# Hybrid attention layer: differential heads, sparse latent heads, gated Strassen output projection

A Trainium2 kernel in Tile, and a series of changes to it. Each change is traced through the code, then its result is given.

The kernel projects a normalised input into gates, index scores, keys, queries and values, runs eight differential heads (`head_a`) and eight top-k latent heads (`head_b`), and multiplies the gated result by `wo` with a seven-product Strassen-style scheme for each `p`. Weights stream through the list `units`: `load_to` stages a unit by DMA in a tag chosen by `ring` (`qk` for the first eight), `split_to` divides it on ScalarE and VectorE into high and low F32R parts (`wh`, `wl`, three slots each; the last four units go to `hh` and `hl` tags), and `use` hands the next unit to the TensorE matmuls. Which weight a matmul gets therefore depends only on the order of `units` and of the `use` calls. Most SBUF tags are reused from phase to phase, and Tile orders the reuse: a new tile of a tag gets its slot at its first write, once an earlier tile of the tag has had its last read. `flags["limit"]` holds back all but the first two units of the final products until the heads are traced.

## The inputs

The reference program's inputs, by name, type and shape:

~~~text
x: float32 [1, 512, 2048]
norm_pre_g: float32 [1, 2048]
w_in: float32 [1, 2048, 8528]
lambda_q1: float32 [1, 64]
lambda_k1: float32 [1, 64]
lambda_q2: float32 [1, 64]
lambda_k2: float32 [1, 64]
subln_g: float32 [1, 128]
kv_norm_g: float32 [1, 256]
idx_k_norm_g: float32 [1, 64]
w_uv: float32 [1, 8, 256, 128]
rel_bias: float32 [32, 16]
w_out: float32 [1, 2048, 2048]
norm_post_g: float32 [1, 2048]
~~~

## The kernel

This version passes the check below.

~~~python
import math
import numpy as np
from concourse import bass, mybir
from concourse.masks import make_identity
F32 = mybir.dt.float32
F32R = mybir.dt.float32r
AF = mybir.ActivationFunctionType
OP = mybir.AluOpType
PSUM = bass.MemoryType.PSUM
DRAM = bass.MemoryType.DRAM
T = 512
D = 2048
KT = 16
H = 8
EPS = 1e-6
NB = 32
MAXD = 128
BIG = 3.4028234663852886e38
TOPK = 128
LEAD = 600
CUTS = ((0, 1), (1, 3), (3, 6), (6, 9), (9, 12), (12, 14), (14, 16))
CK = 336
def hybrid_layer(tc, xT, xn, wck, wT, wva, wuv, wo, vecs, gpost, lams, relb, oneh, out):
    nc = tc.nc
    from contextlib import ExitStack
    with ExitStack() as st:
        S = st.enter_context(tc.tile_pool(name="s", bufs=1))
        P = st.enter_context(tc.tile_pool(name="p", bufs=1, space=PSUM))
        DR = st.enter_context(tc.tile_pool(name="d", bufs=1, space=DRAM))
        def proj_bank():
            return P.tile([128, 512], F32, name="pj", bufs=3)
        def lg_bank():
            return P.tile([128, 512], F32, name="lg", bufs=2)
        def tr_bank():
            return P.tile([128, 512], F32, name="tr", bufs=2)
        def av_bank():
            return P.tile([128, 512], F32, name="av", bufs=1)
        def tmp(name="tq", bufs=2):
            return S.tile([128, 512], F32, name=name, bufs=bufs)
        def bcast(ap, n):
            return bass.AP(tensor=ap.tensor, offset=ap.offset, ap=[[0, 128], [1, n]])
        units = []
        def unit(ap, shape):
            units.append((ap, shape))
        for a, b in CUTS:
            unit(wck[:, a * CK:b * CK], (b - a, CK))
        for u in [8] + [x for m in range(8) for x in (m, 9 + m)] + list(range(17, 24)):
            for hf in range(2):
                unit(wT[u, hf], (8, 128))
        nxt = 24
        for p in range(2):
            for kq in range(8):
                unit(wva[p, kq], (2, 512))
        for _ in range(16):
            for hf in range(2):
                unit(wT[nxt, hf], (8, 128))
            nxt += 1
        for pr in range(4):
            unit(wuv[pr], (2, 256))
            for _ in range(4):
                for hf in range(2):
                    unit(wT[nxt, hf], (8, 128))
                nxt += 1
        plain = len(units)
        B11, B12, B21, B22, T1, T2, T3, T4 = range(8)
        tw = {(p, f, u): DR.tile([128, 1024], F32, name=f"tw{p}{f}{u}")
              for p in range(2) for f in (T1, T2, T3, T4) for u in range(4)}
        ORDER = [[(B11, u) for u in range(4)] + [(f, u) for f in (T4, B21) for u in range(3)] + [(T4, 3), (B21, 3)]
                 + [(f, u) for f in (T1, T2, T3, B22) for u in range(4)],
                 [(f, u) for f in (B11, T2, T3, T4, T1, B22, B21) for u in range(4)]]
        for p in range(2):
            for f, u in ORDER[p]:
                unit(wo[p, f, u] if f < 4 else tw[p, f, u], (2, 512))
        stage, ready, flags = {}, {}, {"begin": None, "limit": plain + 2}
        pos = {"load": 0, "split": 0, "use": 0}
        def lead():
            b = flags["begin"]
            return 0 if b is None else max(0, min(LEAD, tc.cur_priority - b))
        ring = [("wf", 2)] * 2
        def load_to(n):
            while pos["load"] < min(n, len(units), flags["limit"]):
                i = pos["load"]
                ap, shp = units[i]
                c = shp[0] * shp[1]
                if flags["begin"] is None:
                    nm, bf = "qk", 4
                else:
                    nm, bf = ring[0]
                    ring.append(ring.pop(0))
                with tc.high_priority(lead()):
                    if nm == "e":
                        stage[i] = [S.tile([128, 512], F32, name=nm, bufs=bf) for _ in range(2)]
                    else:
                        stage[i] = [S.tile([128, 1024], F32, name=nm, bufs=bf)[:, :c]]
                    m = c // len(stage[i])
                    for q, t in enumerate(stage[i]):
                        nc.sync.dma_start(t, ap[:, q * m:(q + 1) * m] if m < c else ap)
                pos["load"] += 1
        def combine(p, u):
            def add(dst, src):
                nc.gpsimd.dma_start(tw[p, dst, u], wo[p, src, u] if src < 4 else tw[p, src, u], accum_op=OP.add,
                                    max_dma_last_dim=1024)
            for dst, src in ((T1, B11), (T3, B12), (T2, B11), (T4, B21)):
                nc.gpsimd.dma_start(tw[p, dst, u], wo[p, src, u])
            add(T1, B12)
            add(T3, B22)
            yield
            add(T2, T3)
            add(T4, T2)
            yield
        def split_to(n):
            while pos["split"] < min(n, len(units), flags["limit"]):
                i = pos["split"]
                load_to(i + 1)
                nk, n1 = units[i][1]
                t = stage.pop(i)
                if i < len(units) - 4:
                    w = [S.tile([128, 1024], F32R, name=nm, bufs=3) for nm in ("wh", "wl")]
                    w = [[x[:, :nk * n1]] for x in w]
                else:
                    k0 = 2 * (i - len(units) + 4)
                    w = [[S.tile([128, 512], F32R, name=f"{nm}{k0 + k}") for k in range(2)] for nm in ("hh", "hl")]
                m = nk * n1 // max(len(w[0]), len(t))
                def pieces(tiles):
                    return [x[:, o:o + m] for x in tiles for o in range(0, x.shape[1], m)]
                with tc.high_priority(lead()):
                    for src, x, y in zip(pieces(t), pieces(w[0]), pieces(w[1])):
                        nc.scalar.copy(x, src)
                        nc.vector.tensor_tensor(y, src, x.bitcast(F32), op=OP.subtract)
                per = nk // len(w[0])
                ready[i] = [[x[k // per][:, k % per * n1:(k % per + 1) * n1] for k in range(nk)] for x in w]
                pos["split"] += 1
        def use(ahead=3):
            i = pos["use"]
            pos["use"] += 1
            if ahead:
                load_to(i + ahead + (3 if i >= plain else 1))
                split_to(i + ahead)
            return ready.pop(i)
        warm = S.tile([128, 1], F32, name="warm")
        nc.vector.memset(warm, 0.0)
        nc.scalar.activation(warm, warm, AF.Silu)
        idle = S.tile([128, 256], F32, name="pt2a")
        nc.vector.memset(idle, 0.0)
        pre = av_bank()
        for _ in range(4):
            nc.tensor.matmul(pre[:, :256], idle[:, :128], idle, start=True, stop=True)
        onec = S.tile([128, 1], F32, name="onec")
        nc.vector.memset(onec, 1.0)
        ident = S.tile([128, 128], F32, name="ident")
        make_identity(nc, ident)
        gp = S.tile([128, KT + 4], F32, name="gp")
        kg, ig = gp[:, KT:KT + 2], gp[:64, KT + 3:KT + 4]
        xts, hh, hl = [], [], []
        ckp = [lg_bank(), lg_bank(), proj_bank()]
        def triple(ps, a, b, x, y, k):
            nc.tensor.matmul(ps, a, x, start=(k == 0), stop=False)
            nc.tensor.matmul(ps, a, y, start=False, stop=False)
            nc.tensor.matmul(ps, b, x, start=False, stop=(k == KT - 1))
        for n, (ka, kb) in enumerate(CUTS):
            for k in range(ka, kb):
                t = S.tile([128, 512], F32, name=f"go{k}")
                nc.sync.dma_start(t, xT[k])
                xts.append(t)
                if k == 0:
                    nc.sync.dma_start(gp, vecs)
                    load_to(1)
                if k + 1 < KT and k + 1 == kb - 1:
                    load_to(n + 2)
            for k in range(ka, kb):
                a = S.tile([128, 512], F32R, name=f"hh{k}")
                b = S.tile([128, 512], F32R, name=f"hl{k}")
                nc.scalar.activation(a, xts[k], AF.Copy, scale=gp[:, k:k + 1])
                nc.vector.scalar_tensor_tensor(b, xts[k], gp[:, k:k + 1], a.bitcast(F32),
                                               op0=OP.mult, op1=OP.subtract)
                hh.append(a)
                hl.append(b)
            split_to(n + 1)
            wh, wl = use(0)
            for k in range(ka, kb):
                for u in range(3):
                    cs = slice(u * 128, min(u * 128 + 128, CK))
                    triple(ckp[u][:cs.stop - cs.start], wh[k - ka][:, cs], wl[k - ka][:, cs], hh[k], hl[k], k)
        flags["begin"] = tc.cur_priority
        mhalf = S.tile([128, 4], F32, name="mhalf")
        nc.vector.memset(mhalf, -0.5)
        def rstd(dst, ssq, n):
            nc.vector.tensor_scalar(dst, ssq, 1.0 / n, EPS, op0=OP.mult, op1=OP.add)
            flags["pool"] = nc.gpsimd.tensor_tensor(dst, dst, mhalf[:, :dst.shape[1]], op=OP.pow)
        def spread(row, bank):
            for i in range(4):
                nc.tensor.transpose(bank[:, i * 128:(i + 1) * 128], row[:, i:i + 1].to_broadcast([128, 128]), ident)
        ssx = S.tile([128, 8], F32, name="ssx")
        for i in range(4):
            for hf in range(2):
                t = S.tile([128, 1024], F32, name="v", bufs=3)
                nc.sync.dma_start(t, xn[i * 128:(i + 1) * 128, hf * 1024:(hf + 1) * 1024])
                nc.scalar.activation(t, t, AF.Square, accum_out=ssx[:, hf * 4 + i:hf * 4 + i + 1])
        rx = S.tile([128, 4], F32, name="rx")
        nc.vector.tensor_tensor(rx, ssx[:, 0:4], ssx[:, 4:8], op=OP.add)
        rstd(rx, rx, D)
        rB = S.tile([128, 512], F32, name="rB")
        bank = av_bank()
        spread(rx, bank)
        nc.scalar.copy(rB, bank)
        def proj_T(n0=0):
            ps = proj_bank()
            kk = 0
            while kk < KT:
                wh, wl = use()
                for a, b in zip(wh, wl):
                    triple(ps[:, n0:], a, b, hh[kk][:, n0:], hl[kk][:, n0:], kk)
                    kk += 1
            return ps
        def pair(name, bufs):
            return S.tile([128, 2, 512], F32R, name=name, bufs=bufs)
        def split(dst, src):
            nc.scalar.copy(dst[0], src)
            nc.vector.tensor_tensor(dst[1], src, dst[0].bitcast(F32), op=OP.subtract)
        def stacked(dst, t, c0=0):
            for g in range(2):
                r, o = slice(g * 64, g * 64 + 64), slice(64 - g * 64, 128 - g * 64)
                nc.scalar.copy(dst[r, g, c0:], t[r, c0:])
                nc.vector.tensor_tensor(dst[o, g, c0:], t[r, c0:], dst[r, g, c0:].bitcast(F32), op=OP.subtract)
        kz = S.tile([128, 2, 512], F32R, name="kz")
        for g in range(2):
            nc.gpsimd.memset(kz[64 - g * 64:128 - g * 64, g, :].bitcast(F32), 0.0)
        def dots(banks, q, k, kl, i):
            w = 128 * (i + 1)
            ts = slice(i * 128, w)
            for g in range(2):
                nc.tensor.matmul(banks[g][:, :w], q[:, g, ts], k[g][:, :w], start=True, stop=False)
            for g in range(2):
                nc.tensor.matmul(banks[g][:, :w], q[:, g, ts], kl[:, g, :w], start=False, stop=True)
        def scaled(ps, scale, n0=0):
            t = tmp()
            nc.vector.scalar_tensor_tensor(t[:, n0:], ps[:, n0:], scale, rB[:, n0:], op0=OP.mult, op1=OP.mult)
            return t
        ssq = P.tile([128, 4], F32, name="av", bufs=1)
        cks = []
        for u in range(2):
            t = S.tile([128, 512], F32, name="e", bufs=2)
            nc.vector.tensor_tensor(t, ckp[u], rB, op=OP.mult)
            cks.append(t)
        sqs = []
        for u in range(2):
            sq = tmp()
            nc.scalar.activation(sq, cks[u], AF.Square)
            sqs.append(sq)
        for i in range(4):
            for u in range(2):
                nc.tensor.matmul(ssq[:, i:i + 1], sqs[u][:, i * 128:(i + 1) * 128], onec, start=(u == 0), stop=(u == 1))
        rc = S.tile([128, 4], F32, name="rc")
        rstd(rc, ssq, 256)
        rcB = av_bank()
        spread(rc, rcB)
        ck = []
        for u in range(2):
            nc.vector.scalar_tensor_tensor(cks[u], cks[u], kg[:, u:u + 1], rcB, op0=OP.mult, op1=OP.mult)
            c = pair(f"ck{u}", 1)
            split((c[:, 0, :], c[:, 1, :]), cks[u])
            ck.append(c)
        ps = ckp[2]
        ikt = S.tile([128, 512], F32, name="strip", bufs=2)
        nc.vector.tensor_tensor(ikt[:80, :], ps[:80, :], rB[:80, :], op=OP.mult)
        sq = tmp()
        nc.scalar.activation(sq[:64, :], ikt[:64, :], AF.Square)
        ssi = P.tile([128, 4], F32, name="av", bufs=1)
        for i in range(4):
            nc.tensor.matmul(ssi[:, i:i + 1], sq[:64, i * 128:(i + 1) * 128], onec[:64, :], start=True, stop=True)
        ri = S.tile([128, 4], F32, name="ri")
        rstd(ri, ssi, 64)
        riB = av_bank()
        spread(ri, riB)
        iw = S.tile([128, 3, 16], F32, name="iw")
        pw = P.tile([128, 3, 16], F32, name="av", bufs=1)
        for i in range(3):
            nc.tensor.transpose(pw[:, i, :], ikt[64:80, (i + 1) * 128:(i + 2) * 128], ident[64:80, 64:80])
        nc.vector.tensor_scalar(iw, pw, 1.0 / 32, None, op0=OP.mult)
        ikn = S.tile([64, 512], F32, name="pt0b")
        nc.vector.scalar_tensor_tensor(ikn, ikt[:64, :], ig, riB[:64, :], op0=OP.mult, op1=OP.mult)
        ik = S.tile([128, 512], F32R, name="qk", bufs=4)
        for g in range(2):
            nc.scalar.copy(ik[g * 64:g * 64 + 64, :], ikn)
        for g in range(2):
            nc.vector.tensor_tensor(kz[g * 64:g * 64 + 64, g, :], ikn, ik[0:64, :].bitcast(F32), op=OP.subtract)
        rb = S.tile([NB, 16], F32, name="rb")
        nc.sync.dma_start(rb, relb)
        oh = S.tile([NB, 512], F32, name="pt0b")
        nc.sync.dma_start(oh, oneh)
        pb = tr_bank()
        nc.tensor.matmul(pb[:16, :], rb, oh, start=True, stop=True)
        bv = S.tile([16, 640], F32, name="v", bufs=3)
        nc.vector.memset(bv[:, 512:640], -BIG)
        nc.vector.tensor_copy(bv[:, :512], pb[:16, :])
        bd = DR.tile([16, 640], F32, name="bd")
        nc.gpsimd.dma_start(bd, bv)
        W = 768
        def strip(h):
            d = DR.tile([128, W], F32, name="table", bufs=2)
            nc.gpsimd.dma_start(bass.AP(tensor=d.tensor, offset=d.offset, ap=[[W + 1, 128], [1, 640]]),
                                bass.AP(tensor=bd.tensor, offset=bd.offset + h * 640, ap=[[0, 128], [1, 640]]))
            g = S.tile([128, 512], F32, name="strip", bufs=2)
            nc.sync.dma_start(g, d[:, 127:639])
            return g
        subg = S.tile([128, 1], F32, name="subg")
        nc.vector.tensor_scalar(subg, gp[:, KT + 2:KT + 3], 1.0 - (0.8 - 0.6 * math.exp(-0.3 * 0)), None, op0=OP.mult)
        lt = S.tile([128, 4, 64], F32, name="pt0a")
        nc.sync.dma_start(lt, bcast(lams, 256))
        nlam = S.tile([128, 2], F32, name="nlam")
        for i in range(2):
            nc.vector.tensor_tensor(lt[:, 2 * i, :], lt[:, 2 * i, :], lt[:, 2 * i + 1, :], op=OP.mult)
            nc.vector.tensor_reduce(nlam[:, i:i + 1], lt[:, 2 * i, :], axis=mybir.AxisListType.X, op=OP.add)
        nc.scalar.activation(nlam, nlam, AF.Exp)
        nc.vector.tensor_tensor(nlam[:, 0:1], nlam[:, 1:2], nlam[:, 0:1], op=OP.subtract)
        nc.vector.tensor_scalar(nlam[:, 0:1], nlam[:, 0:1], -(0.8 - 0.6 * math.exp(-0.3 * 0)), None, op0=OP.add)
        go = []
        def gate():
            m = len(go)
            ps = proj_T()
            t = tmp()
            nc.vector.tensor_tensor(t, ps, rB, op=OP.mult)
            g = S.tile([128, 512], F32, name=f"go{m}")
            nc.scalar.activation(g, t, AF.Silu)
            go.append(g)
        def select():
            for i in range(1, 4):
                flags["pool"] = nc.gpsimd.affine_select(sc[i][:, i * 128:], sc[i][:, i * 128:], [[-1, 128]], OP.is_ge, -BIG,
                                                        base=0, channel_multiplier=1)
            yield
            for rnd in range(TOPK // 8):
                for i in range(1, 4):
                    m8 = S.tile([128, 8], F32, name=f"m8{i}", bufs=2)
                    nc.vector.max(m8, sc[i])
                    nc.vector.match_replace(sc[i], m8, sc[i], -BIG)
                yield
            for i in range(1, 4):
                nc.vector.tensor_scalar(sc[i], sc[i], -BIG, -BIG, op0=OP.is_gt, op1=OP.mult)
            yield
        gate()
        sc = [None] + [S.tile([128, 128 * (i + 1)], F32, name=f"sc{i}") for i in range(1, 4)]
        for m in range(8):
            ps = proj_T(n0=128)
            t = scaled(ps, 1.0, 128)
            iq = pair("v", 3)
            stacked(iq, t, 128)
            for i in range(1, 4):
                w = 128 * (i + 1)
                banks = [lg_bank(), lg_bank()]
                dots(banks, iq, (ik, ik), kz, i)
                for g in range(2):
                    h = 2 * m + g
                    re = S.tile([128, 512], F32, name="e", bufs=2)
                    nc.scalar.activation(re[:, :w], banks[g][:, :w], AF.Relu)
                    if h == 0:
                        nc.vector.tensor_scalar(sc[i], re[:, :w], iw[:, i - 1, h:h + 1], None, op0=OP.mult)
                    else:
                        nc.vector.scalar_tensor_tensor(sc[i], re[:, :w], iw[:, i - 1, h:h + 1], sc[i],
                                                       op0=OP.mult, op1=OP.add)
            gate()
        sel = select()
        next(sel)
        while len(go) < 16:
            gate()
            next(sel)
        offs = (0, 512, 896, 1152)
        def transpose_p(a):
            pt = []
            for j in range(4):
                w = 512 - 128 * j
                bank = tr_bank()
                for i in range(j, 4):
                    nc.tensor.transpose(bank[:, (i - j) * 128:(i - j + 1) * 128], a[i][:, j * 128:(j + 1) * 128], ident)
                hi = S.tile([128, w], F32R, name=f"pt{j}a")
                lo = S.tile([128, w], F32R, name=f"pt{j}b")
                split((hi, lo), bank[:, :w])
                pt.append((hi, lo))
            return pt
        def values(pt, v, po):
            for j in range(4):
                hi, lo = pt[j]
                for n, (x, y) in enumerate(((0, hi), (0, lo), (1, hi))):
                    nc.tensor.matmul(po[:, j * 128:], v[:, x, j, :], y, start=(j == 0 and n == 0),
                                     stop=(j == 3 and n == 2))
        vh = {}
        def new_v():
            return S.tile([128, 2, 4, 128], F32R, name="v", bufs=3)
        vd = [DR.tile([128, 4, 512], F32, name=f"vd{p}") for p in range(2)]
        def project_va(p):
            banks = [[proj_bank(), proj_bank(), proj_bank(), av_bank()],
                     [lg_bank(), lg_bank(), tr_bank(), tr_bank()]][p]
            for kq in range(8):
                wh, wl = use()
                for i in range(4):
                    ts = slice(i * 128, (i + 1) * 128)
                    for k in range(2):
                        kk = kq * 2 + k
                        nc.tensor.matmul(banks[i], hh[kk][:, ts], wh[k], start=(kk == 0), stop=False)
                        nc.tensor.matmul(banks[i], hh[kk][:, ts], wl[k], start=False, stop=False)
                        nc.tensor.matmul(banks[i], hl[kk][:, ts], wh[k], start=False, stop=(kk == 15))
                if kq % 2:
                    next(sel, None)
            for i in range(4):
                t = tmp()
                nc.scalar.activation(t, banks[i], AF.Copy, scale=rx[:, i:i + 1])
                nc.scalar.dma_start(vd[p][:, i], t)
        def load_va(h):
            t = S.tile([128, 4, 128], F32, name="vr")
            nc.sync.dma_start(t, vd[h // 4][:, :, h % 4 * 128:h % 4 * 128 + 128])
            return t
        def project_vb(pr):
            wh, wl = use()
            banks = [proj_bank().rearrange("p (a c) -> p a c", a=2) for _ in range(2)]
            for i in range(4):
                o = banks[i // 2][:, i % 2, :]
                ts = slice(i * 128, (i + 1) * 128)
                for u in range(2):
                    nc.tensor.matmul(o, ck[u][:, 0, ts], wh[u], start=(u == 0 and i % 2 == 0), stop=False)
                    nc.tensor.matmul(o, ck[u][:, 0, ts], wl[u], start=False, stop=False)
                    nc.tensor.matmul(o, ck[u][:, 1, ts], wh[u], start=False, stop=(u == 1 and i % 2 == 1))
            for hd in range(2):
                v = new_v()
                cs = slice(hd * 128, (hd + 1) * 128)
                for b in range(2):
                    src = banks[b][:, :, cs]
                    split((v[:, 0, 2 * b:2 * b + 2, :], v[:, 1, 2 * b:2 * b + 2, :]), src)
                vh[2 * pr + hd] = v
        def project_qk(scale):
            ps = proj_T()
            t = scaled(ps, scale)
            q = pair("qk", 4)
            split((q[:, 0, :], q[:, 1, :]), t)
            return q
        def softmax_a(h, q, k, kl):
            g = strip(h)
            a = []
            for i in range(4):
                w = 128 * (i + 1)
                gs = g[:, 384 - 128 * i:]
                banks = [lg_bank(), lg_bank()]
                dots(banks, q, (k[:, 0, :], k[:, 1, :]), kl, i)
                e1 = S.tile([128, w], F32, name=f"a{i}")
                e2 = S.tile([128, 512], F32, name="e", bufs=2)[:, :w]
                mx = S.tile([128, 2], F32, name="mx", bufs=4)
                sm = S.tile([128, 2], F32, name="sm", bufs=4)
                for c, e in enumerate((e1, e2)):
                    nc.vector.tensor_tensor_reduce(e, banks[c][:, :w], gs, -1.0, BIG, OP.add, OP.min, mx[:, c:c + 1])
                    nc.scalar.activation(e, e, AF.Exp, bias=mx[:, c:c + 1], scale=-1.0, accum_out=sm[:, c:c + 1])
                nc.vector.reciprocal(sm, sm)
                nc.vector.tensor_scalar(mx[:, 0:1], sm[:, 1:2], nlam[:, 0:1], None, op0=OP.mult)
                nc.scalar.activation(e2, e2, AF.Copy, scale=mx[:, 0:1])
                nc.vector.scalar_tensor_tensor(e1, e1, sm[:, 0:1], e2, op0=OP.mult, op1=OP.add)
                a.append(e1)
            return a
        def head_a(h, q, k, kl):
            pt = transpose_p(softmax_a(h, q, k, kl))
            po = av_bank()
            values(pt, vh.pop(h), po)
            sq = tmp("sq", 1)
            nc.scalar.activation(sq, po, AF.Square)
            nc.vector.scalar_tensor_tensor(go[h], po, subg, go[h], op0=OP.mult, op1=OP.mult)
            ss = P.tile([128, 4], F32, name="tr", bufs=2)
            for i in range(4):
                nc.tensor.matmul(ss[:, i:i + 1], sq[:, i * 128:(i + 1) * 128], onec, start=True, stop=True)
            ro = S.tile([128, 4], F32, name="ro", bufs=2)
            rstd(ro, ss, 128)
            spread(ro, po)
            nc.vector.tensor_tensor(go[h], go[h], po, op=OP.mult)
        def head_b(h, q):
            g = strip(8 + h)
            a = []
            for i in range(4):
                w = 128 * (i + 1)
                gs = g[:, 384 - 128 * i:]
                bank = lg_bank()
                n = 0
                for u in range(2):
                    for x, y in ((0, 0), (0, 1), (1, 0)):
                        nc.tensor.matmul(bank[:, :w], q[u][:, x, i * 128:(i + 1) * 128], ck[u][:, y, :w],
                                         start=(n == 0), stop=(n == 5))
                        n += 1
                e = S.tile([128, w], F32, name=f"a{i}")
                if i:
                    nc.vector.tensor_tensor(e, gs, sc[i], op=OP.add)
                    gs = e
                mx = S.tile([128, 2], F32, name="mx", bufs=4)
                sm = S.tile([128, 2], F32, name="sm", bufs=4)
                nc.vector.tensor_tensor_reduce(e, bank[:, :w], gs, -1.0, BIG, OP.add, OP.min, mx[:, 0:1])
                nc.scalar.activation(e, e, AF.Exp, bias=mx[:, 0:1], scale=-1.0, accum_out=sm[:, 0:1])
                nc.vector.reciprocal(sm[:, 0:1], sm[:, 0:1])
                nc.vector.tensor_scalar(e, e, sm[:, 0:1], None, op0=OP.mult)
                a.append(e)
            pt = transpose_p(a)
            po = av_bank()
            values(pt, vh.pop(h), po)
            nc.vector.tensor_tensor(go[8 + h], po, go[8 + h], op=OP.mult)
        combos = (None for p in range(2) for u in range(4) for _ in combine(p, u))
        def sums():
            with tc.issue_after(flags["pool"].ins):
                next(combos)
        for p in range(2):
            project_va(p)
            if p == 0:
                vr = load_va(0)
        for h in range(8):
            next(sel, None)
            sums()
            v = new_v()
            split((v[:, 0], v[:, 1]), vr)
            vh[h] = v
            if h < 7:
                vr = load_va(h + 1)
            t = scaled(proj_T(), 0.125)
            q = pair("qk", 4)
            stacked(q, t)
            t = scaled(proj_T(), 1.0)
            k = pair("qk", 4)
            kl = kz
            for g in range(2):
                r, o = slice(g * 64, g * 64 + 64), slice(64 - g * 64, 128 - g * 64)
                nc.scalar.copy(k[r, g, :], t[r, :])
                nc.scalar.copy(k[o, g, :], t[r, :])
                nc.vector.tensor_tensor(kl[r, g, :], t[r, :], k[r, g, :].bitcast(F32), op=OP.subtract)
            next(sel, None)
            head_a(h, q, k, kl)
        for _ in sel:
            pass
        lo, up = slice(0, 256), slice(256, 512)
        pairs, F = [], {}
        def split_x(j, cs):
            if j == len(pairs):
                pairs.append([S.tile([128, 512], F32R, name=f"{nm}{j}") for nm in ("hh", "hl")])
            a, b = pairs[j]
            split((a[:, cs], b[:, cs]), go[j][:, cs])
        ring.append(("e", 2))
        def split_y(j):
            y = [S.tile([128, 512], F32R, name=f"{nm}{8 + j}") for nm in ("hl", "hh")]
            split(y, go[8 + j])
            F["a12", j], F["a22", j] = ([x[:, cs] for x in y] for cs in (lo, up))
        for h in range(8):
            if h % 2 == 0:
                project_vb(h // 2)
            sums()
            q = [project_qk(1.0 / 16), project_qk(1.0 / 16)]
            if h == 7:
                for j in range(8):
                    split_x(j, lo)
                    if j < 7:
                        split_y(j)
            head_b(h, q)
            eng = nc.gpsimd if h < 7 else nc.vector
            if h == 6:
                with tc.issue_after(flags["pool"].ins):
                    for a, b, c in ((0, 128, 1024), (256, 384, D), (384, 512, D)):
                        nc.gpsimd.dma_start(out[a:b, :c], xn[a:b, :c])
            flags["pool"] = eng.tensor_tensor(go[h][:, up], go[8 + h][:, up], go[h][:, up], op=OP.subtract)
        flags["limit"] = len(units)
        ring.append(("ck1", 1))
        split_y(7)
        split_x(7, up)
        zhome = [("qk", 4)] * 4 + [("v", 3)] * 3 + [("ck0", 1)]
        whome = [("kz", 1), ("tq", 2), ("tq", 2), ("sq", 1), ("rB", 1), ("pt0a", 1)]
        ws = []
        for nm, bf in whome:
            if nm == "kz":
                t = S.tile([128, 2, 2, 256], F32R, name=nm)
                ws += [(t[:, 0, 0], t[:, 0, 1]), (t[:, 1, 0], t[:, 1, 1])]
            else:
                t = S.tile([128, 2, 256], F32R, name=nm, bufs=bf)
                ws.append((t[:, 0], t[:, 1]))
        ws.append([S.tile([128, 256], F32R, name=nm) for nm in ("pt2a", "pt2b")])
        for j in range(8):
            if j != 7:
                split_x(j, up)
            t = S.tile([128, 512], F32, name=("pt0b", "sc3")[j % 2])
            s3 = S.tile([128, 256], F32, name=("a1", "sc1")[j % 2])
            nc.vector.tensor_tensor(t[:, up], go[j][:, up], go[j][:, lo], op=OP.add)
            nc.gpsimd.tensor_tensor(s3, t[:, up], go[8 + j][:, up], op=OP.subtract)
            nc.gpsimd.tensor_tensor(t[:, lo], t[:, up], go[8 + j][:, lo], op=OP.subtract)
            z = S.tile([128, 2, 512], F32R, name=zhome[j][0], bufs=zhome[j][1])
            split((z[:, 0, :], z[:, 1, :]), t)
            split(ws[j], s3)
            F["s4", j], F["e2", j] = ([z[:, x, cs] for x in range(2)] for cs in (lo, up))
            F["s3", j] = ws[j]
            F["a11", j], F["d1", j] = ([t[:, cs] for t in pairs[j]] for cs in (lo, up))
        banks = [proj_bank, proj_bank, proj_bank, lg_bank, lg_bank, tr_bank, tr_bank, av_bank]
        def bank():
            banks.append(banks.pop(0))
            return banks[-1]()
        def part(ps, form, i, u, w, cs=slice(0, 512)):
            wh, wl = w
            ts = slice(i * 128, (i + 1) * 128)
            for k in range(2):
                kk = 2 * u + k
                a, b = F[form, kk]
                nc.tensor.matmul(ps, a[:, ts], wh[k][:, cs], start=(kk == 0), stop=False)
                nc.tensor.matmul(ps, a[:, ts], wl[k][:, cs], start=False, stop=False)
                nc.tensor.matmul(ps, b[:, ts], wh[k][:, cs], start=False, stop=(kk == 7))
        def unit_of(ps, form, u):
            w = use()
            for i in range(2):
                part(ps[i], form, i, u, w)
        def product(form):
            ps = [bank(), bank()]
            for u in range(4):
                unit_of(ps, form, u)
            return ps
        ssy = S.tile([128, 4, 4], F32, name="ssy")
        ys = {}
        def sub(dst, a, b, eng=None):
            (eng or nc.vector).tensor_tensor(dst, a, b, op=OP.subtract)
        def square(y, i, n):
            junk = S.tile([128, 512], F32, name="a3")
            w = y.shape[1]
            nc.scalar.activation(junk[:, :w], y, AF.Square, accum_out=ssy[:, i, n:n + 1])
        def done(y, i, n, gB):
            square(y, i, n)
            nc.vector.tensor_tensor(y, y, gB, op=OP.mult)
            ys[i, n] = y
        def others(i, n):
            base = S.tile([128, 1], F32, name="base", bufs=2)
            c, d = [x for x in range(4) if x != n][1:]
            nc.vector.tensor_tensor(base, ssy[:, i, 0:1], ssy[:, i, c:c + 1], op=OP.add)
            nc.vector.tensor_tensor(base, base, ssy[:, i, d:d + 1], op=OP.add)
            nc.vector.tensor_scalar(base, base, 1.0 / D, EPS, op0=OP.mult, op1=OP.add)
            return base
        def more(dst, i, n, base):
            nc.vector.scalar_tensor_tensor(dst, ssy[:, i, n:n + 1], 1.0 / D, base, op0=OP.mult, op1=OP.add)
        def rows(i, q):
            return out[i * 128:(i + 1) * 128, q * 512:(q + 1) * 512]
        def final(i, ry, xs):
            nc.gpsimd.tensor_tensor(ry, ry, mhalf[:, 0:1], op=OP.pow)
            for q in range(4):
                y = ys[i, q]
                if xs[q] is None:
                    nc.scalar.activation(y, y, AF.Copy, scale=ry)
                    nc.gpsimd.dma_start(rows(i, q), y, accum_op=OP.add)
                    continue
                if i == 1 and q == 1:
                    t = S.tile([128, 512], F32, name="sc3")
                    nc.scalar.activation(t, y, AF.Copy, scale=ry)
                    nc.gpsimd.tensor_tensor(y, t, xs[q], op=OP.add)
                else:
                    nc.vector.scalar_tensor_tensor(y, y, ry, xs[q], op0=OP.mult, op1=OP.add)
                nc.sync.dma_start(rows(i, q), y)
        for p in range(2):
            n1, n2 = 2 * p, 2 * p + 1
            res = [S.tile([128, 512], F32, name=f"go{8 * p + j}") for j in range(8)]
            ra, rb_, rc_, rd = (res[2 * x:2 * x + 2] for x in range(4))
            gBs = []
            for n in (n1, n2):
                gB = S.tile([128, 512], F32, name="strip", bufs=2)
                nc.gpsimd.dma_start(gB, bcast(gpost[n], 512))
                gBs.append(gB)
            P1 = product("a11")
            for i in range(2):
                nc.scalar.copy(ra[i], P1[i])
            if p == 0:
                P4, P2 = [bank(), bank()], [bank(), bank()]
                for us in (range(3), range(3, 4)):
                    for ps, form in ((P4, "a22"), (P2, "a12")):
                        for u in us:
                            unit_of(ps, form, u)
                for i in range(2):
                    nc.scalar.copy(rb_[i], P4[i])
                for i in range(2):
                    nc.vector.tensor_tensor(rc_[i], P2[i], ra[i], op=OP.add)
                    done(rc_[i], i, n1, gBs[0])
                P5 = product("d1")
                for i in range(2):
                    nc.scalar.copy(rd[i], P5[i])
                P6 = product("e2")
                for i in range(2):
                    sub(ra[i], P6[i], ra[i])
                    sub(rb_[i], rb_[i], ra[i], nc.gpsimd)
                    sub(ra[i], ra[i], rd[i], nc.gpsimd)
                P7 = product("s3")
                for i in range(2):
                    nc.vector.tensor_tensor(rb_[i], P7[i], rb_[i], op=OP.add)
                    sub(rd[i], ra[i], P7[i])
                    done(rb_[i], 2 + i, n1, gBs[0])
                    done(rd[i], 2 + i, n2, gBs[1])
                P3 = product("s4")
                for i in range(2):
                    sub(ra[i], ra[i], P3[i])
                    done(ra[i], i, n2, gBs[1])
                continue
            P6 = product("e2")
            for i in range(2):
                sub(rd[i], P6[i], ra[i])
            P7 = product("s3")
            for i in range(2):
                sub(rc_[i], rd[i], P7[i])
            P4 = product("a22")
            for i in range(2):
                sub(rb_[i], P4[i], rc_[i])
                done(rb_[i], 2 + i, n1, gBs[0])
            k = S.tile([128, 2, 512], F32, name="kz")
            t = [k[:, 0], k[:, 1]] + [S.tile([128, 512], F32, name=nm, bufs=bf) for nm, bf in whome[1:5]]
            xs = {0: [None, None] + t[:2], 1: t[2:], 2: [None] * 4, 3: [None] * 4}
            for i in range(2):
                for q in range(4):
                    if xs[i][q] is not None:
                        nc.sync.dma_start(xs[i][q], xn[i * 128:(i + 1) * 128, q * 512:(q + 1) * 512])
            P5 = product("d1")
            for i in range(2):
                base = others(2 + i, n2)
                sub(rc_[i], rc_[i], P5[i])
                done(rc_[i], 2 + i, n2, gBs[1])
                ry = S.tile([128, 1], F32, name="ry", bufs=2)
                more(ry, 2 + i, n2, base)
                sub(rd[i], rd[i], P5[i])
                final(2 + i, ry, xs[2 + i])
            P3 = product("s4")
            for i in range(2):
                sub(rd[i], rd[i], P3[i])
                done(rd[i], i, n2, gBs[1])
            w = [use() for u in range(4)]
            for i in range(2):
                base = others(i, n1)
                ry = S.tile([128, 1], F32, name="ry", bufs=2)
                ys[i, n1] = ra[i]
                cuts = (0, 512) if i == 0 else (0, 256, 512)
                for a, b in zip(cuts, cuts[1:]):
                    cs = slice(a, b)
                    ps = bank()[:, cs]
                    for u in range(4):
                        part(ps, "a12", i, u, w[u], cs)
                    nc.vector.tensor_tensor(ra[i][:, cs], ps, ra[i][:, cs], op=OP.add)
                    square(ra[i][:, cs], i, n1)
                    more(ry if b == 512 else base, i, n1, base)
                    nc.vector.tensor_tensor(ra[i][:, cs], ra[i][:, cs], gBs[0][:, cs], op=OP.mult)
                final(i, ry, xs[i])
def _bucket_rows():
    n = np.arange(512)[::-1].astype(np.int64)
    me = NB // 2
    nf = np.maximum(n, 1).astype(np.float32)
    large = me + (np.log(nf / np.float32(me)) / np.float32(math.log(MAXD / me)) * np.float32(NB - me)).astype(np.int32)
    b = np.where(n < me, n, np.minimum(large, NB - 1))
    return (np.arange(NB)[:, None] == b[None, :]).astype(np.float32)
def _layout(inputs):
    f = {k: np.asarray(v) for k, v in inputs.items()}
    x = f["x"].reshape(T, D)
    w = f["w_in"].reshape(D, -1)
    blk = lambda c: w[:, c:c + 128]
    cols = [blk(7424 + 128 * m) for m in range(8)]
    cols += [blk(3072 + 128 * m) for m in range(8)]
    cols += [blk(6400 + 128 * m) for m in range(8)]
    for h in range(8):
        for o in (0, 1024):
            cols.append(np.concatenate([w[:, o + h * 64:o + h * 64 + 64], w[:, o + 512 + h * 64:o + 512 + h * 64 + 64]], 1))
    cols += [blk(4096 + 128 * m) for m in range(16)]
    def tiles(c, nk):
        n = c.shape[1]
        return c.reshape(KT // nk, nk, 128, n).transpose(0, 2, 1, 3).reshape(KT // nk, 128, nk * n)
    wt = np.stack([tiles(c, 8) for c in cols])
    wck = np.concatenate([w[:, 6144:6400], w[:, 8448:8528]], 1)
    pad = np.zeros(64, np.float32)
    vecs = np.concatenate([f["norm_pre_g"].reshape(KT, 128).T, f["kv_norm_g"].reshape(2, 128).T,
                           f["subln_g"].reshape(128, 1),
                           np.concatenate([f["idx_k_norm_g"].reshape(64), pad])[:, None]], 1)
    wva = np.stack([tiles(w[:, 2048 + 512 * p:2560 + 512 * p], 2) for p in range(2)])
    uv = f["w_uv"].reshape(4, 2, 2, 128, 128)
    wuv = uv.transpose(0, 3, 2, 1, 4).reshape(4, 128, 512)
    wout = f["w_out"].reshape(2, 1024, 2, 2, 512).transpose(2, 0, 3, 1, 4)
    wo = wout.reshape(2, 4, 4, 2, 128, 512).transpose(0, 1, 2, 4, 3, 5).reshape(2, 4, 4, 128, 1024)
    return {
        "xT": np.ascontiguousarray(x.T).reshape(KT, 128, T),
        "xn": x,
        "wck": wck.reshape(KT, 128, CK).transpose(1, 0, 2).reshape(128, KT * CK),
        "wT": wt, "wva": wva, "wuv": wuv, "wo": wo,
        "vecs": vecs,
        "gpost": f["norm_post_g"].reshape(4, 512),
        "lams": np.concatenate([f[f"lambda_{x}"].reshape(64) for x in ("q1", "k1", "q2", "k2")]),
        "relb": f["rel_bias"],
        "oneh": _bucket_rows(),
    }
def kernel(**inputs):
    import concourse.bacc as _bacc
    import concourse.tile as _tile
    from concourse.bass_utils import run_bass_kernel_spmd as _run
    nc = _bacc.Bacc("TRN2", target_bir_lowering=False, num_devices=1)
    arrays, args = {}, []
    for name, a in _layout(inputs).items():
        a = np.ascontiguousarray(a)
        arrays[f"in_{name}_dram"] = a
        args.append(nc.dram_tensor(f"in_{name}_dram", a.shape, mybir.dt.from_np(a.dtype), kind="ExternalInput").ap())
    args.append(nc.dram_tensor("out_0_dram", (T, D), F32, kind="ExternalOutput").ap())
    with _tile.TileContext(nc, schedule_with_timeline_sim=True) as tc:
        hybrid_layer(tc, *args)
    r = _run(nc, [arrays], core_ids=[0])
    return r.results[0]["out_0_dram"].reshape(1, T, D)
~~~

## The check

Each version is built for the chip and then run in the instruction-level simulator with its race detector on. The run must end, and the outputs must be finite and agree with the reference within bounds. A version can fail by a data race (a PSUM bank conflict among them), a semaphore race, a deadlock, NaN or inf, wrong values, a read of memory that it has not written, or a refusal by the build. The simulator fills memory that was never written with NaN and refuses most reads of bytes that still belong to an earlier tile. Tile gives a tile its slot at its first write; tiles of one tag take their slots in the order in which the code first writes them, while other ready work may be reordered; a deadlock over slots is found when the kernel is built.

## Change 1, to the kernel above

~~~diff
--- before.py
+++ after.py
@@ -344,6 +344,8 @@
             t = scaled(ps, 1.0, 128)
             iq = pair("v", 3)
             stacked(iq, t, 128)
+            if m == 0:
+                gate()
             for i in range(1, 4):
                 w = 128 * (i + 1)
                 banks = [lg_bank(), lg_bank()]
~~~

The change adds a `gate()` call in the first pass of the `m` loop, between `stacked` and the `dots` calls, and keeps the one at the end of that pass. Two things are to be checked: whether every `proj_T` call still takes from `units` the `wT` block meant for its caller, and whether `select` still finishes all its rounds before `head_b` reads `sc`.

`units` lists the `wT` blocks as 8, 0, 9, 1, 10, 2, 11 and so on to 7, 16, then 17 to 23, two units each. `_layout` puts index-query columns in blocks 0 to 7 and gate columns in blocks 8 to 23. `proj_T` names no block; each call takes the next two units through `use()`. The calls now run gate, `iq` 0, gate, gate, `iq` 1, gate, `iq` 2. The second gate of the first pass fills `go[2]` from block 1 instead of 10, and `m == 1` builds `iq` from block 10. The shift lasts through the loop: `go[2]` to `go[8]` come from blocks 1 to 7, and `iq` 1 to 7 from blocks 10 to 16.

`select` yields 18 times. The loop `while len(go) < 16:` now makes six gates, so `next(sel)` runs 1 + 6 times by its end, then 8 times in `project_va`, and the calls in the `head_a` loop take the last three before `head_b`. All rounds finish, but they rank scores built mostly from gate weights. Seven gates are wrong for every token, so the output is wrong.

Verdict: it gives wrong values.

Result: the version gave wrong values.

~~~text
output 0 (1, 512, 2048): relative error 9.873e-01 (under 2e-2 is asked for); farthest at (0, 363, 4): -10.452445983886719 for 11.568363189697266
~~~

## Change 2, to the kernel above

~~~diff
--- before.py
+++ after.py
@@ -71,7 +71,7 @@
         for p in range(2):
             for f, u in ORDER[p]:
                 unit(wo[p, f, u] if f < 4 else tw[p, f, u], (2, 512))
-        stage, ready, flags = {}, {}, {"begin": None, "limit": plain + 2}
+        stage, ready, flags = {}, {}, {"begin": None, "limit": plain + 3}
         pos = {"load": 0, "split": 0, "use": 0}
         def lead():
             b = flags["begin"]
@@ -94,7 +94,7 @@
                         stage[i] = [S.tile([128, 1024], F32, name=nm, bufs=bf)[:, :c]]
                     m = c // len(stage[i])
                     for q, t in enumerate(stage[i]):
-                        nc.sync.dma_start(t, ap[:, q * m:(q + 1) * m] if m < c else ap)
+                        (nc.sync if i else nc.scalar).dma_start(t, ap[:, q * m:(q + 1) * m] if m < c else ap)
                 pos["load"] += 1
         def combine(p, u):
             def add(dst, src):
@@ -137,6 +137,7 @@
                 load_to(i + ahead + (3 if i >= plain else 1))
                 split_to(i + ahead)
             return ready.pop(i)
+        load_to(1)
         warm = S.tile([128, 1], F32, name="warm")
         nc.vector.memset(warm, 0.0)
         nc.scalar.activation(warm, warm, AF.Silu)
@@ -164,7 +165,6 @@
                 xts.append(t)
                 if k == 0:
                     nc.sync.dma_start(gp, vecs)
-                    load_to(1)
                 if k + 1 < KT and k + 1 == kb - 1:
                     load_to(n + 2)
             for k in range(ka, kb):
@@ -344,6 +344,8 @@
             t = scaled(ps, 1.0, 128)
             iq = pair("v", 3)
             stacked(iq, t, 128)
+            if m == 0:
+                gate()
             for i in range(1, 4):
                 w = 128 * (i + 1)
                 banks = [lg_bank(), lg_bank()]
@@ -357,7 +359,8 @@
                     else:
                         nc.vector.scalar_tensor_tensor(sc[i], re[:, :w], iw[:, i - 1, h:h + 1], sc[i],
                                                        op0=OP.mult, op1=OP.add)
-            gate()
+            if m:
+                gate()
         sel = select()
         next(sel)
         while len(go) < 16:
@@ -555,7 +558,6 @@
                         nc.gpsimd.dma_start(out[a:b, :c], xn[a:b, :c])
             flags["pool"] = eng.tensor_tensor(go[h][:, up], go[8 + h][:, up], go[h][:, up], op=OP.subtract)
         flags["limit"] = len(units)
-        ring.append(("ck1", 1))
         split_y(7)
         split_x(7, up)
         zhome = [("qk", 4)] * 4 + [("v", 3)] * 3 + [("ck0", 1)]
~~~

The change raises `limit` to `plain + 3`, issues unit 0's load earlier and from `nc.scalar`, moves the `m == 0` gate before `dots`, and drops `ck1` from `ring`. Two things are to be checked: whether the load of unit `plain + 2` gets a slot whose release waits on nothing behind that load, and whether `gate` and the `iq` projections still consume `wT` units in listed order.

`plain` is 7 + 48 + 16 + 32 + 36 = 139, so unit `plain + 2` is 141. `ring` becomes `wf`, `wf`, `e` when 106 units are loaded, so units divisible by three take both `e` slots: 138, then 141. `use` of unit 138 calls `load_to(142)`, which the new limit admits. The `e` slots are freed by the split of 138, traced at `use` of 136; that split needs the `wh` and `wl` slots of 135, freed by the first `project_qk` of `h == 7`. All of this stands before the load. The next write of `e` is the load of 144 at `use` of 139; it waits for the split of 141, which takes the `wh` and `wl` slots of 138 and waits on no later load. Without `ck1`, each staging slot is still freed by an earlier unit's split.

`units` lists blocks 8, 0, 9, 1, 10. The calls are the opening gate, `iq` 0, the moved gate, `iq` 1, gate: `if m:` leaves one gate per pass, and `dots` calls no `use`. The early `load_to(1)` sets `pos["load"]` to 1, and `split_to(1)` reads the tile that this DMA writes.

Verdict: it passes the check.

Result: the version passed the check.

## Change 3, to the kernel above

~~~diff
--- before.py
+++ after.py
@@ -357,7 +357,8 @@
                     else:
                         nc.vector.scalar_tensor_tensor(sc[i], re[:, :w], iw[:, i - 1, h:h + 1], sc[i],
                                                        op0=OP.mult, op1=OP.add)
-            gate()
+            if m:
+                gate()
         sel = select()
         next(sel)
         while len(go) < 16:
~~~

The change skips the `gate()` call at the end of the first pass of the `m` loop, leaving the `while len(go) < 16` loop to make up the count. Two things are to be checked: whether each later `proj_T` call receives the `wT` unit that `units` lists for its caller, and whether the extra `next(sel)` call stays within what the `select` generator yields.

`units` lists the `wT` blocks as 8, 0, 9, 1, 10, 2 and so on to 7, 16, then 17 to 23. By `_layout`, blocks 0 to 7 hold index queries and blocks 8 to 23 hold gates. `proj_T` takes whatever two units come next. With no gate in the first pass the calls run gate, `iq` 0, `iq` 1, gate, `iq` 2, gate. `iq` 1 therefore takes block 9, a gate block, and the gate that follows fills `go[1]` from block 1. For `m` from 1 to 7, `iq` reads block 8 + m and `go[m]` reads block m. The loop ends with eight gates, and the `while` loop then takes blocks 16 to 23 for `go[8]` to `go[15]`, which are the listed ones.

`select` yields 1 + 16 + 1 = 18 times. The first `next(sel)` and the eight in the `while` loop make nine, so none raises `StopIteration`, and the later calls pass a default or drain it. The rounds complete on scores whose queries for `m` 1 to 7 are gate projections, and `go[1]` to `go[7]` are query projections, so the values are wrong.

Verdict: it gives wrong values.

Result: the version gave wrong values.

~~~text
output 0 (1, 512, 2048): relative error 9.569e-01 (under 2e-2 is asked for); farthest at (0, 406, 330): -16.78388023376465 for 8.592836380004883
~~~

## Change 4, on top of change 2

~~~diff
--- before.py
+++ after.py
@@ -71,7 +71,7 @@
         for p in range(2):
             for f, u in ORDER[p]:
                 unit(wo[p, f, u] if f < 4 else tw[p, f, u], (2, 512))
-        stage, ready, flags = {}, {}, {"begin": None, "limit": plain + 3}
+        stage, ready, flags = {}, {}, {"begin": None, "limit": plain + 2}
         pos = {"load": 0, "split": 0, "use": 0}
         def lead():
             b = flags["begin"]
@@ -85,6 +85,10 @@
                 if flags["begin"] is None:
                     nm, bf = "qk", 4
                 else:
+                    if i == plain:
+                        ring.append(("kz", 1))
+                    if i == plain + 8:
+                        ring[ring.index(("kz", 1))] = ("ck1", 1)
                     nm, bf = ring[0]
                     ring.append(ring.pop(0))
                 with tc.high_priority(lead()):
~~~

The change lowers `limit` to `plain + 2` and adds `kz` to `ring` at unit `plain`, replacing it by `ck1` at unit `plain + 8`. Two things are to be checked: whether each staging tile in `kz` can get its slot without waiting for the `ws` tile there to finish its `s3` products, and whether `ck[1]` has its last read before `ck1` is loaded.

`plain` is 7 + 48 + 16 + 32 + 36 = 139. When unit 139 is loaded, `ring` is `wf`, `wf`, `e`, and the append puts `kz` fourth: 139 and 140 go to `wf`, 141 to `e`, 142 to `kz`. `use` of 138 asks for nothing past unit 141, so unit 142 is loaded by `use` of 139, inside `product("a11")`. The code has by then written the `ws` tile of `kz` in `split(ws[j], s3)`. `kz` has one slot, so unit 142 waits for that tile's last reads: `F["s3", 0]` and `F["s3", 1]`, used with unit 159 when `p` is 0 and with unit 175 when `p` is 1.

Unit 142 is the last `B11` unit of the first product. `wh` and `wl` tiles are first written in unit order, so units 159 and 175 cannot be split before 142. The load of 142 waits for `ws`, `ws` for those products, they for the split of 142, and that split for its load.

`ck[1]` is last read in `head_b(7)`, and `ck1` is first loaded for unit 150, traced later. That place holds; the circle on `kz` remains a deadlock.

Verdict: it deadlocks.

Result: the version deadlocked.

~~~text
DeadlockException: Deadlock detected!
Tile wf_7763 (needed by I-7764, InstDMACopy from kernel.py::101) is waiting for a slot of tag 'wf' (without tag= or offset=, a tile's tag is its name) of pool 's' (bufs=2); all of that tag's slots are held by wf_7703, wf_7705.
Tile e_7807 (needed by I-7809, InstDMACopy from kernel.py::101) is waiting for a slot of tag 'e' (without tag= or offset=, a tile's tag is its name) of pool 's' (bufs=2); all of that tag's slots are held by e_7725, e_7726.
Tile strip_8301 (needed by I-8302, InstDMACopy from kernel.py::659) is waiting for a slot of tag 'strip' (without tag= or offset=, a tile's tag is its name) of pool 's' (bufs=2); all of that tag's slots are held by strip_7691, strip_7693.
[cut]
~~~

## Change 5, on top of change 2

This one passes the check and is taken as given; later changes start from it.

~~~diff
--- before.py
+++ after.py
@@ -85,8 +85,11 @@
                 if flags["begin"] is None:
                     nm, bf = "qk", 4
                 else:
-                    nm, bf = ring[0]
-                    ring.append(ring.pop(0))
+                    if i == plain + 5:
+                        ring.append(("ck1", 1))
+                    nm, bf = ring[0] if i != plain + 2 else ("kz", 1)
+                    if i != plain + 2:
+                        ring.append(ring.pop(0))
                 with tc.high_priority(lead()):
                     if nm == "e":
                         stage[i] = [S.tile([128, 512], F32, name=nm, bufs=bf) for _ in range(2)]
@@ -94,7 +97,7 @@
                         stage[i] = [S.tile([128, 1024], F32, name=nm, bufs=bf)[:, :c]]
                     m = c // len(stage[i])
                     for q, t in enumerate(stage[i]):
-                        (nc.sync if i else nc.scalar).dma_start(t, ap[:, q * m:(q + 1) * m] if m < c else ap)
+                        nc.sync.dma_start(t, ap[:, q * m:(q + 1) * m] if m < c else ap)
                 pos["load"] += 1
         def combine(p, u):
             def add(dst, src):
@@ -165,6 +168,7 @@
                 xts.append(t)
                 if k == 0:
                     nc.sync.dma_start(gp, vecs)
+                    load_to(1)
                 if k + 1 < KT and k + 1 == kb - 1:
                     load_to(n + 2)
             for k in range(ka, kb):
~~~

## Change 6, on top of change 5

~~~diff
--- before.py
+++ after.py
@@ -71,7 +71,7 @@
         for p in range(2):
             for f, u in ORDER[p]:
                 unit(wo[p, f, u] if f < 4 else tw[p, f, u], (2, 512))
-        stage, ready, flags = {}, {}, {"begin": None, "limit": plain + 3}
+        stage, ready, flags = {}, {}, {"begin": None, "limit": plain + 2}
         pos = {"load": 0, "split": 0, "use": 0}
         def lead():
             b = flags["begin"]
@@ -97,7 +97,7 @@
                         stage[i] = [S.tile([128, 1024], F32, name=nm, bufs=bf)[:, :c]]
                     m = c // len(stage[i])
                     for q, t in enumerate(stage[i]):
-                        nc.sync.dma_start(t, ap[:, q * m:(q + 1) * m] if m < c else ap)
+                        (nc.sync if i else nc.scalar).dma_start(t, ap[:, q * m:(q + 1) * m] if m < c else ap)
                 pos["load"] += 1
         def combine(p, u):
             def add(dst, src):
@@ -168,7 +168,6 @@
                 xts.append(t)
                 if k == 0:
                     nc.sync.dma_start(gp, vecs)
-                    load_to(1)
                 if k + 1 < KT and k + 1 == kb - 1:
                     load_to(n + 2)
             for k in range(ka, kb):
~~~

The change lowers `limit` to `plain + 2`, issues unit 0's load from `nc.scalar`, and removes the second `load_to(1)` call. Two things are to be checked: whether unit `plain + 2` is first written to `kz` ahead of the `ws` tile of that tag, and whether unit 0 is loaded into its `qk` tile before `split_to` reads it.

`plain` is 7 + 48 + 16 + 32 + 36 = 139, so the limit is now 141 and `use` of unit 138 loads nothing past unit 140. Unit 141, the one sent to `("kz", 1)`, is loaded by `use` of 139 inside `product("a11")`. Before that point the code writes the `ws` tile of `kz` in `split(ws[j], s3)`, so `ws` takes the single slot first. It is released after the last reads of `F["s3", 0]` and `F["s3", 1]`: with unit 159 when `p` is 0 and with unit 175 when `p` is 1.

Unit 141 is the third `B11` unit of the first product. `wh` and `wl` tiles are first written in unit order, so units 159 and 175 are split only after 141. The load of 141 waits for `ws`, `ws` for the two `s3` products, those for splits behind the split of 141, and that split for the load.

Unit 0 is loaded by the `load_to(1)` before `warm`, and `split_to(1)` reads the `qk` tile its DMA writes, an order Tile keeps. That place holds, but the `kz` circle cannot be scheduled.

Verdict: it deadlocks.

Result: the version deadlocked.

~~~text
DeadlockException: Deadlock detected!
Tile e_7723 (needed by I-7725, InstDMACopy from kernel.py::100) is waiting for a slot of tag 'e' (without tag= or offset=, a tile's tag is its name) of pool 's' (bufs=2); all of that tag's slots are held by e_7699, e_7700.
Tile wf_7745 (needed by I-7746, InstDMACopy from kernel.py::100) is waiting for a slot of tag 'wf' (without tag= or offset=, a tile's tag is its name) of pool 's' (bufs=2); all of that tag's slots are held by wf_7703, wf_7705.
Tile strip_8301 (needed by I-8302, InstDMACopy from kernel.py::658) is waiting for a slot of tag 'strip' (without tag= or offset=, a tile's tag is its name) of pool 's' (bufs=2); all of that tag's slots are held by strip_7691, strip_7693.
[cut]
~~~
